# A change to a kernel

A Trainium2 kernel in Tile. Each change is traced through the code before it is run; then its result is given, and at the end why.

## The inputs

From the reference program:

~~~python
D_MODEL = 1024
BATCH = 1
SEQ = 256
DEPTH = 2
HEAD_DIM = 64
NA_HEADS = 8
GQA_Q_HEADS = 8
GQA_KV_HEADS = 2
GRID_W = 64
NA_WIN_ROWS = 8
NA_WIN_COLS = 16
SWA_WINDOW = 128
SWA_BLOCK = 128
ROPE_THETA = 10000.0
PEER_HEADS = 8
PEER_N_KEYS = 128
PEER_N_EXPERTS = PEER_N_KEYS * PEER_N_KEYS
PEER_TOPK = 16
PEER_KEY_DIM = 256
PEER_CHUNK = 128
N_BRANCH = 2
EPS = 1e-6
NA_WIDTH = NA_HEADS * HEAD_DIM
GQA_Q_WIDTH = GQA_Q_HEADS * HEAD_DIM
GQA_KV_WIDTH = GQA_KV_HEADS * HEAD_DIM
IN_SPLITS = (NA_WIDTH, 2 * NA_WIDTH, 3 * NA_WIDTH,
             3 * NA_WIDTH + GQA_Q_WIDTH,
             3 * NA_WIDTH + GQA_Q_WIDTH + GQA_KV_WIDTH,
             3 * NA_WIDTH + GQA_Q_WIDTH + 2 * GQA_KV_WIDTH)
IN_COLS = IN_SPLITS[-1] + N_BRANCH * D_MODEL
CTX_LEN = 256
D_MIX = D_MODEL
W_ATTN = D_MIX // 4
W_FOURIER = D_MIX // 4
W_CONV = D_MIX // 4
W_POOL = D_MIX // 4
N_Q_HEADS = W_ATTN // HEAD_DIM
N_KV_HEADS = 2
Q_PER_KV = N_Q_HEADS // N_KV_HEADS
N_FOURIER_HEADS = 4
def setup_inputs(seed=0):
    out = dict(first_inputs(seed))
    for name, value in second_inputs(seed + 1).items():
        if name != "x":
            out[name + "_2"] = value
    return out
def setup_inputs(seed=0):
    import zlib
    import numpy as np
    out = dict(_drawn_inputs(seed))
    spreads = {}
    factors = {'norm_mix': 6.101,
     'gate_bias': 8.0,
     'qk_norm': 7.759,
     'na_rpb': 3.153,
     'swa_sink': 8.0,
     'norm_ffn': 5.435,
     'g_norm1_2': 5.109,
     'g_norm2_2': 10.591,
     'q_norm_g_2': 8.0,
     'k_norm_g_2': 8.0,
     'conv_dw_b_2': 55.588,
     'conv_ln_g_2': 64.0,
     'conv_ln_b_2': 64.0,
     'pool_scale_2': 7.326}
    for name, (base, spread) in spreads.items():
        noise = np.random.default_rng([zlib.crc32(name.encode()), seed]).standard_normal(out[name].shape)
        drawn = base * np.exp(spread * noise) if base else spread * noise
        out[name] = __import__('jax').numpy.asarray(drawn.astype(out[name].dtype))
    for name, factor in factors.items():
        out[name] = (out[name] * factor).astype(out[name].dtype)
    return out
~~~

## The kernel

This version passes the check below. Parts that the changes do not touch are left out, as marked.

~~~python
from contextlib import ExitStack
import numpy as np
import concourse.bacc as bacc
import concourse.bass as bass
import concourse.tile as tile
from concourse import mybir
from concourse.bass_utils import run_bass_kernel_spmd
F32 = mybir.dt.float32
F32R = mybir.dt.float32r
F16 = mybir.dt.float16
I32 = mybir.dt.int32
U32 = mybir.dt.uint32
AF = mybir.ActivationFunctionType
OP = mybir.AluOpType
AX = mybir.AxisListType
PSUM = bass.MemoryType.PSUM
L = 2
D = 1024
S = 256
# ... lines 20 to 41 left out
def arrange(i):
# ... lines 43 to 61 left out
    a["qkg_col"] = np.concatenate([i["qk_norm"], i["qk_norm"]], axis=2).transpose(0, 2, 1)
# ... lines 63 to 101 left out
    wp = np.zeros((L, 128, 2, 128), f32)
# ... lines 103 to 121 left out
    for g, w in enumerate(WINDOWS):
        lo = np.clip(t - w // 2, 0, S)
        hi = np.clip(t - w // 2 + w, 0, S)
        for j in range(S):
            pm[g, lo[j]:hi[j], j] = 1.0 / (hi[j] - lo[j])
# ... lines 127 to 131 left out
class Stream:
    def __init__(self, tc, pool, raw, ahead):
        self.nc, self.pool, self.R, self.A = tc.nc, pool, raw, ahead
        self.plan, self.raw, self.done = [], {}, {}
        self.n_dma = self.n_split = self.n_take = 0
        self.kept = 0
    def add(self, key, ap, split=True, lo="v"):
        self.plan.append((key, ap, split, lo))
    def _dma(self):
        i = self.n_dma
        t = self.pool.tile([128, 1024], F32, tag="raw", name=f"raw{i}", bufs=self.R)
        self.nc.sync.dma_start(t, self.plan[i][1])
        self.raw[i] = t
        self.n_dma += 1
    def _split(self):
        i = self.n_split
        nc = self.nc
        _, _, split, lo_eng = self.plan[i]
        while self.n_dma <= i:
            self._dma()
        raw = self.raw.pop(i)
        if not split:
            self.done[i] = (raw, None)
        else:
            hi = self.pool.tile([128, 1024], F32R, tag="hi", name=f"hi{i}", bufs=self.A + 1)
            lo = self.pool.tile([128, 1024], F32R, tag="lo", name=f"lo{i}", bufs=self.A + 1)
            nc.scalar.activation(hi, raw, AF.Copy)
            eng = nc.gpsimd if lo_eng == "p" else nc.vector
            eng.tensor_tensor(lo, raw, hi.bitcast(F32), op=OP.subtract)
            self.done[i] = (hi, lo)
# ... lines 162 to 183 left out
class Tasks:
    def __init__(self):
        self.live, self.low = [], []
    def add(self, gen, low=False):
        (self.low if low else self.live).append(gen)
    def start(self, gen):
        if next(gen, self) is not self:
            self.live.append(gen)
    def tick(self, n=1):
        for _ in range(n):
            for gens in (self.live, self.low):
                for g in list(gens):
                    if next(g, gens) is gens:
# ... lines 197 to 200 left out
class Kernel:
    def __init__(self, ctx, tc, I, out):
        self.ctx, self.tc, self.nc, self.I, self.out = ctx, tc, tc.nc, I, out
# ... lines 204 to 206 left out
        self.wp = ent("wp", bufs=1)
        self.ps = ent("ps", bufs=1, space=PSUM)
# ... lines 209 to 222 left out
    def bank(self, tag, name=None):
        self.uid += 1
        return self.ps.tile([128, 512], F32, tag=tag, name=f"{name or tag}{self.uid}",
                            bufs={"a": 4, "b": 2, "c": 2}[tag])
    def small(self, pool, shape, dt, tag, bufs=2):
        self.uid += 1
        return pool.tile(shape, dt, tag=tag, name=f"{tag}{self.uid}", bufs=bufs)
# ... lines 230 to 235 left out
    def hilo(self, hi, lo, src, eng=None):
        self.nc.scalar.activation(hi, src, AF.Copy)
        (eng or self.nc.vector).tensor_tensor(lo, src, hi.bitcast(F32), op=OP.subtract)
    def mm3(self, ps, sh, sl, mh, ml, first, last):
        mm = self.nc.tensor.matmul
        mm(ps, sh, mh, start=first, stop=False)
        mm(ps, sh, ml, start=False, stop=False)
        mm(ps, sl, mh, start=False, stop=last)
# ... lines 244 to 255 left out
    def transpose(self, out, in_):
        self.nc.tensor.transpose(out, in_, self.ident)
    def load_gain(self, ap):
        self.nc.sync.dma_start(self.gain, self.row(ap, D))
    def norm_part(self, t, h, sq, x=None):
        if h == 0:
            self.nss[t] = self.small(self.cst, [128, 2], F32, "nss", 4)
        o = slice(h * 512, h * 512 + 512)
        x = self.xt[t // 2][:, t % 2, :] if x is None else x
        self.nc.scalar.activation(sq[:, o], x[:, o], AF.Square, accum_out=self.nss[t][:, h:h + 1])
    def norm_end(self, t, xn, gain=True, x=None):
        nc = self.nc
        x = self.xt[t // 2][:, t % 2, :] if x is None else x
# ... lines 269 to 272 left out
        for h in range(2):
            o = slice(h * 512, h * 512 + 512)
# ... lines 275 to 282 left out
    def norm_T(self, t, xn, tag="c"):
        hl = self.hl
        for h in range(2):
            ps = self.bank(tag)
# ... lines 287 to 289 left out
            ks, tt = slice(4 * h, 4 * h + 4), slice(t * 128, t * 128 + 128)
            self.hilo(hl[:, ks, 0, tt], hl[:, ks, 1, tt], v)
    def rope_tables(self, pool, which, gain, scale, name):
# ... lines 293 to 296 left out
        g = gain[:, None, :].to_broadcast([128, 2, 64])
# ... lines 298 to 307 left out
    def head_norm(self, pool, src, heads):
        nc = self.nc
        tt = src.shape[1]
        n = tt * heads
# ... lines 312 to 318 left out
        nc.vector.tensor_reduce(ss[:, :n], sv, axis=AX.X, op=OP.add)
        self.rpow(pool, rs[:, :n], ss[:, :n], n, 1.0 / 64)
        r4 = rs[:, :n].rearrange("p (t h) -> p t h", t=tt)[:, :, :, None].to_broadcast([128, tt, heads, 64])
# ... lines 322 to 326 left out
    def rotate(self, pool, qn, tables, which, dst):
# ... lines 328 to 332 left out
        cb = c[:, :, None, :].to_broadcast([128, tt, h, 64])
        sb = s[:, :, None, :].to_broadcast([128, tt, h, 64])
        for i, (x, y) in enumerate(self.halves(which)):
# ... lines 336 to 338 left out
    def pairs_T(self, src, dst, gain=None):
        nc = self.nc
        tt = src.shape[1]
        ps = self.bank("c")
# ... lines 343 to 346 left out
        if gain is None:
            nc.scalar.activation(dst, v, AF.Copy)
        else:
            nc.vector.tensor_scalar(dst, v, gain, None, op0=OP.mult)
    def plan_mixer(self, l):
        st, I = self.st, self.I
        for c in QKV:
            for s in range(4 if c < 4 else 2):
                if c < 4:
                    st.add(("qkv", l, c, s), I["w_qkv"][l, c, s], lo="p" if l == 0 and c == 3 and s < 2 else "v")
# ... lines 357 to 363 left out
        for b in ("na", "swa"):
            for h in range(4):
                st.add((b, l, h), I["w_" + b][l, h], lo="p" if b == "swa" else "v")
        for c in range(2):
            for s in range(4):
                st.add(("out", l, c, s), I["w_out"][l, c, s], lo="p" if c == 0 and s < 2 else "v")
    def proj_tok(self, hl, keys, n, tts, banks, tail=False, ks=None):
        kk = 1024 // n
        ns = len(keys)
        hold = ns if n == 256 else min(ns, self.st.A + 1) if tail else 0
        w = {}
        def run(j, s):
            ts = slice(tts[j] * 128, tts[j] * 128 + 128)
            wh, wl = w[s]
            for i in range(kk):
                k = (ks[s] if ks else s) * kk + i
                self.mm3(banks[j], hl[:, k, 0, ts], hl[:, k, 1, ts], wh[:, i, :], wl[:, i, :],
                         s == 0 and i == 0, s == ns - 1 and i == kk - 1)
        def take(s, held):
            w[s] = [z.rearrange("p (k c) -> p k c", c=n) for z in self.st.take(keys[s], held)]
        for s in range(ns - hold):
# ... lines 385 to 387 left out
            if s == ns - 1:
# ... lines 389 to 391 left out
        for s in range(ns - hold, ns):
            take(s, s - ns + hold)
            if n == 512:
                run(0, s)
        for j in range(len(tts)) if hold else ():
            if j or n == 256:
                for s in range(ns - hold, ns):
                    run(j, s)
                    if j == len(tts) - 1:
                        self.st.ahead(ns - 1 - s)
                        if s < ns - 1:
# ... lines 403 to 411 left out
    def halves2(self, tag):
        ps = self.bank(tag).rearrange("p (t c) -> p t c", t=2)
        return ps, [ps[:, 0, :], ps[:, 1, :]]
    def mixer(self, l):
        nc, I, tc = self.nc, self.I, self.tc
        with ExitStack() as es:
            big = es.enter_context(tc.tile_pool(name=f"mb{l}", bufs=1))
# ... lines 419 to 442 left out
            def post(c, t, ps):
                ts = slice(t * 128, t * 128 + 128)
                if c == 2:
                    nc.scalar.activation(va[:, t, :], ps, AF.Copy)
# ... lines 447 to 450 left out
                if c == 3:
# ... lines 452 to 454 left out
                    for _ in range(LAGM[0]):
                        yield
                for _ in range(LAGM[1]):
                    yield
                v = qn.rearrange("p t h d -> p (t h d)")
                pt = self.bank("c").rearrange("p (a t) -> p a t", a=4)
                for a in range(4):
                    self.transpose(pt[:, a, :], v[:, a * 128:(a + 1) * 128])
                dst = (qaT, kaT, None, qbT)[c][:, :, ts]
                if c == 3:
                    nc.scalar.activation(dst, pt, AF.Copy)
                else:
                    nc.vector.tensor_scalar(dst, pt, gcol[:, c:c + 1], None, op0=OP.mult)
            def post_kv(ps):
                nc.scalar.activation(vb, ps[:, :, 128:256], AF.Copy)
# ... lines 470 to 473 left out
                nc.scalar.activation(d[:, :, :, 1, :], d[:, :, :, 0, :], AF.Copy)
                for _ in range(LAGM[2]):
                    yield
                self.pairs_T(d.rearrange("p t h j d -> p t (h j d)"), kbT)
            bias = {}
            def bias_load(h):
                if h < 8:
                    bias[h] = self.small(wk, [128, 2, 256], F32, "nab", 4)
                    nc.gpsimd.dma_start(bias[h], I["na_bias"][l, :, h])
            for h in range(2):
                bias_load(h)
            def pair(b, a):
                hs = (2 * a, 2 * a + 1)
                sls = (slice(0, 64), slice(64, 128))
                n = 256 + b
                pvs = [self.bank("a").rearrange("p (t c) -> p t c", t=2) for _ in hs]
                for t in range(2):
                    for h, sl, pv in zip(hs, sls, pvs):
                        q = (qaT, qbT)[b][sl, a, :]
                        k = kaT[sl, a, :] if b == 0 else kbT[sl, h // 4, :]
                        nc.tensor.matmul(pv[:, t, :], q[:, t * 128:(t + 1) * 128], k, start=True, stop=True)
                ss = []
                for h, pv in zip(hs, pvs):
                    s = self.small(wk, [128, 2, 257], F32, "sc", 4)
                    if b == 0:
                        bias_load(h + 2)
                    nc.vector.tensor_tensor(s[:, :, :256], pv, bias.pop(h) if b == 0 else mask, op=OP.add)
                    if b:
                        nc.gpsimd.tensor_copy(s[:, :, 256], sink[:, h:h + 1].to_broadcast([128, 2]))
                    mx = self.small(wk, [128, 2], F32, "mx", 4)
                    den = self.small(wk, [128, 2], F32, "den", 4)
                    nc.vector.tensor_reduce(mx, s[:, :, :n], axis=AX.X, op=OP.max, negate=True)
                    for t in range(2):
                        nc.scalar.activation(s[:, t, :n], s[:, t, :n], AF.Exp, bias=mx[:, t:t + 1],
                                             accum_out=den[:, t:t + 1])
                    ss.append((s, den))
                for s, den in ss:
                    nc.vector.reciprocal(den, den)
                    for t in range(2):
                        nc.vector.tensor_scalar(s[:, t, :256], s[:, t, :256], den[:, t:t + 1], None, op0=OP.mult)
                for _ in range(4):
                    yield
                pts = []
                for s, _ in ss:
                    pw = self.bank("c").rearrange("p (k t) -> p k t", k=2)
                    for kt in range(2):
                        for t in range(2):
                            self.transpose(pw[:, kt, t * 128:(t + 1) * 128], s[:, t, kt * 128:(kt + 1) * 128])
                    pT = self.small(wk, [128, 2, 256], F32, "pT")
                    nc.scalar.activation(pT, pw, AF.Copy)
                    pts.append(pT)
                    yield
                o = self.bank("a")
                for kt in range(2):
                    for h, sl, pT in zip(hs, sls, pts):
                        v = va[:, kt, 64 * h:64 * h + 64] if b == 0 else vb[:, kt, 64 * (h // 4):64 * (h // 4) + 64]
                        nc.tensor.matmul(o[sl, :256], v, pT[:, kt, :], start=kt == 0, stop=kt == 1)
                self.hilo(oT[:, b, a, 0, :], oT[:, b, a, 1, :], o[:, :256])
            for n, c in enumerate(QKV):
                if n == 3:
                    self.condition()
                if c == 4:
                    ps, halves = self.halves2("b")
                    for _ in self.proj_tok(hl, [("kvb", l, s) for s in range(2)], 256, (0, 1), halves):
# ... lines 538 to 540 left out
                banks = [self.bank("a") for _ in range(2)]
                for y, _ in enumerate(self.proj_tok(hl, [("qkv", l, c, s) for s in range(4)], 512, (0, 1), banks)):
# ... lines 543 to 549 left out
            todo = [(0, a) for a in range(4)] + [(1, a) for a in range(4)]
            n = 0
            for ct in range(16):
                ps = self.bank("b")[:, :256]
                for _ in self.proj_T(ps, hl, ("gl", l, ct), 256):
                    self.bg.tick()
                    if n % 4 == 0 and todo:
                        self.bg.start(pair(*todo.pop(0)))
                    n += 1
                nc.scalar.activation(gt[:, ct, :], ps, AF.Tanh, bias=gb[:, ct:ct + 1], scale=0.5)
                self.mod_step(l)
            while todo:
                self.bg.start(pair(*todo.pop(0)))
                self.bg.tick(4)
            m0 = big.tile([128, 8, 256], F32, name="m0")
            for b, key in ((0, "na"), (1, "swa")):
                if b:
                    self.bg.drain()
                for h in range(4):
                    wh, wl = [z.rearrange("p (k c) -> p k c", k=4) for z in self.st.take((key, l, h))]
                    ps = self.bank("b")
                    for j in range(2):
                        cs = slice(j * 128, (j + 1) * 128)
# ... lines 573 to 576 left out
                    cs = slice(2 * h, 2 * h + 2)
# ... lines 578 to 584 left out
                    nc.scalar.activation(mT[:, cs, 0, :], m, AF.Copy, scale=0.5)
# ... lines 586 to 588 left out
            for c in range(2):
                banks = [self.bank("a") for _ in range(2)]
                for j in self.proj_tok(mT, [("out", l, c, s) for s in range(4)], 512, (0, 1), banks, tail=c == 1):
                    if j is not None:
                        xv = self.xt[0][:, j, c * 512:(c + 1) * 512]
                        nc.vector.tensor_tensor(xv, xv, banks[j], op=OP.add)
                        if c == 0:
                            xn.append(self.small(wk, [128, D], F32, "xn"))
# ... lines 597 to 606 left out
    def peer_order(self):
        o = [("d", 0), ("d", 1)]
        for b in range(NB):
            o.append(("u", b))
            if b + 2 < NB:
                o.append(("d", b + 2))
        return o
    def plan_peer(self, l):
        st, I = self.st, self.I
        for _ in range(sum(FILL)):
            self.plan_mod(l)
        for h in range(16):
            st.add(("pq", l, h), I["w_pq"][l, h], lo="p")
# ... lines 620 to 627 left out
        if ("m", l + 1) in self.stages:
            for _ in range(sum(FILLP)):
                self.plan_mod(l + 1)
    def peer(self, l):
        nc, I, tc = self.nc, self.I, self.tc
        with ExitStack() as es:
            if not self.chained:
                for _ in range(sum(FILL)):
# ... lines 636 to 639 left out
            big = es.enter_context(tc.tile_pool(name=f"pm{l}", bufs=1))
# ... lines 641 to 647 left out
            flat = [p.tile([128, max(e - o for o, e in BLK[i::2]) * TD], F32, name=f"gel{i}")
                    for i, p in enumerate((big, side))]
            gel = [z.rearrange("p (i t) -> p i t", t=TD) for z in flat]
            X = big.tile([128, 2, D], F32, name="X")
            xq = self.small(big, [128, D], F32, "gr", 6)
            for h in range(2):
                o = slice(512 * h, 512 * h + 512)
                nc.vector.scalar_tensor_tensor(xq[:, o], self.xt[0][:, 1, o], self.nrs[1], self.gain[:, o],
                                               op0=OP.mult, op1=OP.mult)
            for g in range(2):
                for z in range(2):
                    nc.scalar.dma_start(X[64 * z:64 * z + 64, g, :], xq[64 * g:64 * g + 64, :])
# ... lines 660 to 666 left out
            nc.vector.tensor_copy(iX, it[:, :, None].to_broadcast([128, 128, 16]))
# ... lines 668 to 676 left out
            T = {"i": big.tile([128, 128], F16, name="Ti"), "j": big.tile([128, 128], F16, name="Tj"),
# ... lines 678 to 684 left out
            def score(t, h, tag):
                q = q1.pop(h) if t else q0[:, h]
                ps = self.bank(tag)
# ... lines 688 to 692 left out
            def combine(t, h0):
                hs = slice(h0, h0 + 4)
# ... lines 695 to 698 left out
                nc.vector.tensor_tensor(cand[:, :, 0:16], v0[:, :, 0:1].to_broadcast([128, 4, 16]), v1, op=OP.add)
                nc.vector.tensor_tensor(cand[:, :, 16:72].rearrange("p h (a b) -> p h a b", a=7),
                                        v0[:, :, 1:8, None].to_broadcast([128, 4, 7, 8]),
                                        v1[:, :, None, 0:8].to_broadcast([128, 4, 7, 8]), op=OP.add)
                nc.vector.tensor_tensor(cand[:, :, 72:80], v0[:, :, 8:16], v1[:, :, 0:1].to_broadcast([128, 4, 8]),
# ... lines 704 to 723 left out
                for p in range(2):
                    eq = self.small(wk, [128, 4, 16, 16], F16, "eq", 1)
                    nc.vector.tensor_tensor(eq, rk[:, p, :, :, None].to_broadcast([128, 4, 16, 16]),
                                            f16[:, None, None, :].to_broadcast([128, 4, 16, 16]), op=OP.is_equal)
                    nc.vector.tensor_tensor(eq, eq, sif[:, :, p, None, :].to_broadcast([128, 4, 16, 16]), op=OP.mult)
                    yield
                    nc.vector.tensor_reduce(ij[:, p, t, hs], eq, axis=AX.X, op=OP.add)
                    yield
            def gates(t):
                e = self.small(wk, [128, 8, 16], F32, "ge", 1)
                d = self.small(wk, [128, 8], F32, "gd", 1)
                nc.vector.tensor_tensor(e, tp[:, t], tp[:, t, :, 0:1].to_broadcast([128, 8, 16]), op=OP.subtract)
                yield
                nc.scalar.activation(e, e, AF.Exp)
                yield
                nc.vector.tensor_reduce(d, e, axis=AX.X, op=OP.add)
                nc.vector.reciprocal(d, d)
                if not t:
                    nc.vector.tensor_scalar(d, d, 1024.0, None, op0=OP.mult)
                nc.vector.tensor_tensor(e, e, d[:, :, None].to_broadcast([128, 8, 16]), op=OP.mult)
                ready["e", t] = e.rearrange("p h k -> p (h k)")
            def routing():
# ... lines 746 to 754 left out
                rooms = [(slice(64 * g, 64 * g + 64), slice(64 * z, 64 * z + 64), g) for g in range(2) for z in range(2)]
# ... lines 756 to 768 left out
                for _ in range(2):
                    yield
                ps = self.bank("c")
# ... lines 772 to 784 left out
            def others():
# ... lines 786 to 789 left out
                def gather(kind, q):
                    rows = []
                    for g in range(2):
                        r = self.small(big, [128, D], F32, "gr", 6)
                        nc.gpsimd.indirect_dma_start(
                            out=r, out_offset=None, in_=I["rows"] if kind == "u" else up,
                            in_offset=bass.IndirectOffsetOnAxis(ap=idx[:, g, q:q + 1], axis=0))
                        rows.append(r)
                    return kind, q, rows
                def work(kind, q, rows):
                    if kind == "u":
                        for g, r in enumerate(rows):
                            nc.vector.tensor_tensor_reduce(out=r, in0=r, in1=X[:, g], scale=1.0, scalar=0.0,
                                                           op0=OP.mult, op1=OP.add, accum_out=dot[:, g, q:q + 1])
                        if q % BATCH == BATCH - 1:
                            assert "gs" in ready
                            v = slice(q + 1 - BATCH, q + 1)
# ... lines 807 to 809 left out
                    if not acc:
                        acc.extend(self.bank("a") for _ in range(4))
                    ss = []
                    for g in range(2):
                        s = self.small(big, [128, 64], F32, "S", 4)
                        nc.scalar.activation(s, m64, AF.Copy, scale=dot[:, g, q:q + 1])
                        ss.append(s)
                    for d in range(2):
                        for g, r in enumerate(rows):
# ... lines 819 to 821 left out
                for q in range(NQ):
                    seq.append(("v", q))
                    if q + BATCH + 1 < NQ:
                        seq.append(("u", q + BATCH + 1))
                flying, credit = [], 0
                for z in seq:
# ... lines 828 to 831 left out
                    flying.append(gather(*z))
# ... lines 833 to 838 left out
            def build(b, ticks):
# ... lines 840 to 845 left out
                def hots(t0):
                    ts = slice(t0, t0 + 16)
# ... lines 848 to 851 left out
                    nc.vector.tensor_tensor(oj, iX, T["j"][:, None, ts].to_broadcast([128, 128, 16]), op=OP.is_equal)
                    nc.vector.tensor_tensor(om, isl.to_broadcast([128, 16, IB]),
                                            T["i"][:, ts, None].to_broadcast([128, 16, IB]), op=OP.is_equal)
                    nc.vector.tensor_tensor(og, om[:, :, None].to_broadcast([128, 16, 2, IB]),
                                            T["g"][:, ts, :, None].to_broadcast([128, 16, 2, IB]), op=OP.mult)
# ... lines 857 to 859 left out
                for t0 in range(0, TD, 16):
                    (oj, og), nxt = nxt, hots(t0 + 16) if t0 + 16 < TD else None
                    for a in range(0, 16, tn):
# ... lines 863 to 866 left out
                        ps = self.bank("c")
# ... lines 868 to 878 left out
            for h in range(8):
                ps = self.bank("b")
                for p in range(2):
                    for _ in self.proj_T(ps[:, p * 256:(p + 1) * 256], hl, ("pq", l, 2 * h + p), 256):
# ... lines 883 to 887 left out
                nc.scalar.activation(qs, v[:, :, 128:], AF.Copy)
                nc.scalar.activation(q0[:, h], v[:, :, :128], AF.Copy)
# ... lines 890 to 894 left out
            def weights(c, b):
# ... lines 896 to 898 left out
                self.hilo(Wh, Wl, gel[b % 2][:, o:o + 2, :])
# ... lines 900 to 905 left out
            def up(Wh, Wl, i, wh, wl, first, last):
                for d in range(2):
                    ds = slice(d * 512, (d + 1) * 512)
                    self.mm3(acc[d], Wh[:, i], Wl[:, i], wh[:, ds], wl[:, ds], first, last)
            order = self.peer_order()
            for n, (kind, b) in enumerate(order):
                cb = range(BLK[b][0] // 2, BLK[b][1] // 2)
                if kind == "d":
                    for c in cb:
                        if b == 1 and bp is None and ("T" in ready or c == cb[0] + 6):
# ... lines 916 to 920 left out
                        ps = self.bank("b")
# ... lines 922 to 934 left out
                else:
                    if not acc:
                        acc.extend(self.bank("a") for _ in range(4))
# ... lines 938 to 941 left out
                    for c in cb:
# ... lines 943 to 952 left out
                        if c >= 62:
                            last.append((c, Wh, Wl))
# ... lines 955 to 995 left out
    def plan_block2(self, l):
        st, I = self.st, self.I
        cv = [(("cv", l, c), I["w_cv"][l, c]) for c in (0, 2, 1, 3)]
        tk = {c: [(("tk", l, c, s), I["w_tk"][l, c, s]) for s in range(2)] for c in range(4)}
        for n, (key, ap) in enumerate(cv + tk[1] + tk[0] + tk[2] + tk[3]):
            st.add(key, ap, lo="p" if n > 4 or l and n < 2 else "v")
        for c, s in self.out2_order(l):
            st.add(("out2", l, c, s), I["w_out2"][l, c, s], lo="p" if s != 2 else "v")
        for k0, k1 in FFP:
            for c in range(k0, k1):
                for i in (c, 22 + c):
                    st.add(("fi", l, i), I["w_fi"][l, i], lo="p" if i == 22 else "v")
            for c in range(2):
                for s in range(k0 // 2, k1 // 2):
                    st.add(("fo", l, c, s), I["w_fo"][l, c, s])
    def plan_mod(self, l):
        self.plan_turn[l] ^= 1
        for _ in range(2) if self.plan_turn[l] and self.mod_plan[l] < 48 else ():
# ... lines 1014 to 1018 left out
    def mod_step(self, l):
# ... lines 1020 to 1028 left out
        ws = []
        for h in range(2):
            self.st.kept = h
            ws.append(self.st.take(("mod", l, n + h))[0])
        if n % 16 == 0:
            self.mod_ps = self.bank("b" if l and n < 16 else "a")
        ps = self.mod_ps
        for q in range(4):
            nc.tensor.matmul(ps[32 * q:32 * q + 32, :], self.scz[:, k, :], ws[q // 2][:, q % 2 * 512:q % 2 * 512 + 512],
# ... lines 1038 to 1040 left out
        if n % 16 == 14:
            m = self.small(self.cst1, [128, 512], F32, "modr", 1)
            nc.scalar.activation(m, ps, AF.Copy)
            def ev():
                pt = self.bank("c")
                for s in range(4):
                    self.transpose(pt[:, s * 128:(s + 1) * 128], m[:, s * 128:(s + 1) * 128])
                v = pt.rearrange("p (s q z) -> p s q z", s=4, q=4)
# ... lines 1049 to 1063 left out
    def gate_rows(self, l, blk, tag):
        for c, g in enumerate(self.gate[:len(self.toks(l)) // 2]):
            for h in range(2):
                ps = self.bank(tag)
                for k in range(4):
                    z = blk * 8 + 4 * h + k
                    self.transpose(ps[:, k * 128:(k + 1) * 128],
                                   self.mod[l][:, c, z:z + 1].to_broadcast([128, 128]))
                self.nc.scalar.activation(g[:, h * 512:(h + 1) * 512], ps, AF.Copy)
# ... lines 1073 to 1075 left out
    def pair_T(self, l, i, v, xn, ys, tag="a"):
        nc, hl = self.nc, self.hl2
        gs, sh = self.gs[:, l, i, v], self.mod[l][:, v, 24 * i:24 * i + 8]
        ts = slice(v * 256, v * 256 + 256)
        for kp in range(4):
            ps = self.bank(tag).rearrange("p (k t) -> p k t", k=2)
# ... lines 1082 to 1086 left out
            for n in range(2):
# ... lines 1088 to 1090 left out
                else:
                    nc.scalar.activation(y[:, n], ps[:, n], AF.Identity, bias=sh[:, k:k + 1], scale=gs[:, k:k + 1])
            self.hilo(hl[:, 2 * kp:2 * kp + 2, 0, ts], hl[:, 2 * kp:2 * kp + 2, 1, ts], y,
# ... lines 1094 to 1108 left out
    def enter4(self, keys, mid):
        hl = self.hl2
        ps = [self.bank("bc"[i % 2]) for i in range(4)]
        ws = [[z.rearrange("p (k c) -> p k c", k=8) for z in self.st.take(key, i)] for i, key in enumerate(keys)]
        def run(i, v, ks):
            wh, wl = ws[i]
            ts = slice(v * 256, v * 256 + 256)
            for k in ks:
                self.mm3(ps[i][:, ts], wh[:, k, :], wl[:, k, :], hl[:, k, 0, ts], hl[:, k, 1, ts], k == 0, k == 7)
# ... lines 1118 to 1127 left out
    def enter(self, l, xn, ys):
# ... lines 1129 to 1133 left out
        for j in range(2):
            ps = self.bank("b").rearrange("p (i t) -> p i t", i=2)
            for i in range(2):
                for _ in self.proj_T(ps[:, i], self.hl2, ("cv", l, 2 * i + j), 256):
# ... lines 1138 to 1140 left out
                self.pre.append(ps[:, i])
# ... lines 1142 to 1146 left out
        nc, I, cst = self.nc, self.I, self.cst2
# ... lines 1148 to 1154 left out
    def block2(self, l):
        nc, I, tc = self.nc, self.I, self.tc
        tts = self.toks(l)
        with ExitStack() as es:
            big = es.enter_context(tc.tile_pool(name=f"lm{l}", bufs=1))
# ... lines 1160 to 1162 left out
            xn = [z[:, 0], z[:, 1]] + [self.small(wm, [128, D], F32, "p2") for _ in range(len(tts) - 2)]
            mid = lambda: list(self.pair_T(l, 1, 0, xn, self.room(wm)))
            if l == 0:
                ctx = iter(())
                for c in range(2):
                    banks = self.wide_banks(c, tts)
                    keys = [("out2", l, c, s) for s in OUT2]
                    for j in self.proj_tok(self.hl2, keys, 512, tts, banks, tail=c == 1, ks=OUT2):
                        if c == 0:
                            next(conv_out, None)
                        if j is None:
# ... lines 1174 to 1191 left out
        with ExitStack() as es:
            big = es.enter_context(tc.tile_pool(name=f"lf{l}", bufs=1))
            wf = es.enter_context(tc.tile_pool(name=f"lx{l}", bufs=2))
            self.ffn(l, big, wf, pre)
    def out2_x(self, l, wk, xn, conv_out):
        banks = [[self.bank("a") for _ in range(2)] for _ in range(2)]
        def run(t, c, s, w):
            ts = slice(t * 128, t * 128 + 128)
            wh, wl = [z.rearrange("p (k c) -> p k c", k=2) for z in w]
            for i in range(2):
                k = 2 * s + i
                self.mm3(banks[c][t], self.hl2[:, k, 0, ts], self.hl2[:, k, 1, ts], wh[:, i, :], wl[:, i, :],
# ... lines 1204 to 1210 left out
        for _ in conv_out:
            pass
        ws = [self.st.take(("out2", l, c, s), c) for c, s in order[6:]]
        for t in range(2):
            for c in range(2):
                run(t, c, OUT2[3], ws[c])
# ... lines 1217 to 1219 left out
    def wide_banks(self, c, tts):
        return [self.bank("a" if c == 0 else "bc"[j % 2]) for j in range(len(tts))]
    def gated_add(self, wk, ps, t, c):
        nc = self.nc
        cs = slice(c * 512, (c + 1) * 512)
# ... lines 1225 to 1228 left out
    def branches(self, l, big, wk):
        nc, I, hl = self.nc, self.I, self.hl2
        n = len(self.toks(l))
        tts = range(n)
        T = 128 * n
        ns = n // 2
# ... lines 1235 to 1248 left out
        qT = big.tile([128, 2, 2, 256], F32, name="q2T")
        kT = big.tile([128, 2, 512], F32, name="k2T")
        v2 = big.tile([128, 4, 128], F32, name="v2")
# ... lines 1252 to 1257 left out
        def gated(j, pa, pg):
            v = lambda z: z.rearrange("p (s t) -> p s t", s=ns)
            th = self.small(wk, [128, 512], F32, "f512")
            nc.scalar.activation(th[:, :T], pg, AF.Tanh, scale=0.5)
            nc.vector.scalar_tensor_tensor(glu[:, j, :ns, 15:271], v(th[:, :T]), 1.0, v(pa), op0=OP.add, op1=OP.mult)
        def taps():
            for i in range(62):
                w, j = i // 2, i % 2
                src, acc = glu[:, j, :ns, w:w + 256], cacc[:, j, :ns]
                if w == 0:
                    nc.vector.tensor_scalar(acc, src, dw[:, j, 0:1], dwb[:, j:j + 1], op0=OP.mult, op1=OP.add)
                else:
                    nc.vector.scalar_tensor_tensor(acc, src, dw[:, j, w:w + 1], acc, op0=OP.mult, op1=OP.add)
                if i % 3 == 2:
                    yield
        def conv_out():
            z = self.small(wk, [128, 2, 2, 512], F32, "f2048", 1)
            xc, sq = z[:, 0], z[:, 1]
            d = self.small(wk, [128, 4], F32, "vs")
            nc.scalar.activation(d[:, :1], dwb[:, 0:1], AF.Silu)
            for j in range(2):
                ps = self.bank("b")
                for k in range(2):
                    nc.tensor.matmul(ps[:, :T], center[:, k, j * 128:(j + 1) * 128],
                                     cacc[:, k, :ns].rearrange("p s t -> p (s t)"), start=k == 0, stop=k == 1)
                nc.scalar.activation(xc[:, j, :T], ps[:, :T], AF.Copy)
                nc.scalar.activation(sq[:, j, :T], ps[:, :T], AF.Square)
            yield
            pv = self.bank("c")
            for j in range(n):
                for k in range(2):
                    nc.tensor.matmul(pv[:, j * 128:(j + 1) * 128], sq[:, k, j * 128:(j + 1) * 128], self.ones,
                                     start=k == 0, stop=k == 1)
            vs = self.small(wk, [128, 4], F32, "vs")
            rs = self.small(wk, [128, 4], F32, "vr")
            nc.vector.tensor_copy(vs[:, :n], pv[:, :T].rearrange("p (j z) -> p j z", z=128)[:, :, 0])
            self.rpow(wk, rs[:, :n], vs[:, :n], n, 1.0)
            yield
            if l:
                yield
            pr = self.bank("c")
            for j in range(n):
                self.transpose(pr[:, j * 128:(j + 1) * 128], rs[:, j:j + 1].to_broadcast([128, 128]))
            for j in range(2):
                nc.vector.tensor_tensor(xc[:, j, :T], xc[:, j, :T], pr[:, :T], op=OP.mult)
                nc.scalar.activation(sq[:, j, :T], xc[:, j, :T], AF.Silu, bias=lnb[:, j:j + 1], scale=lng[:, j:j + 1])
            yield
            for j in range(2):
                ps = self.bank("b")
                for k in range(2):
                    nc.tensor.matmul(ps[:, :T], w_pw[:, k, j * 128:(j + 1) * 128], sq[:, k, :T],
                                     start=k == 0, stop=k == 1)
                self.hilo(hl[:, 4 + j, 0, :T], hl[:, 4 + j, 1, :T], ps[:, :T])
            yield
        def token_in(c, order, tag, tick, then):
            pairs = [self.halves2(tag) for _ in range(len(order) // 2)]
            keys = [("tk", l, c, s) for s in range(2)]
            for j in self.proj_tok(hl, keys, 256, order, [v for _, h in pairs for v in h]):
                if j is not None and j % 2:
                    then(j // 2, pairs[j // 2][0])
                tick()
        start_kv = lambda s, ps: self.bg.start(post_kv(s, ps))
        start_q = lambda s, ps: self.bg.start(post_q(s, ps))
        def post_kv(s, ps):
            nc.scalar.activation(v2[:, 2 * s:2 * s + 2, :], ps[:, :, 128:256], AF.Copy)
            kn = self.head_norm(wk, ps[:, :, 0:128], 2)
            yield
            kn = kn()
            d = self.small(wk, [128, 2, 2, 2, 64], F32, "r512", 1)
            if s == 0:
                nc.vector.tensor_tensor(d[:, :, :, 0, :], kn,
                                        qkg[:, 1, None, None, :].to_broadcast([128, 2, 2, 64]), op=OP.mult)
            else:
                self.rotate(wk, kn, tk, 1, d[:, :, :, 0, :])
            nc.scalar.activation(d[:, :, :, 1, :], d[:, :, :, 0, :], AF.Copy)
            for _ in range(LAG):
                yield
            self.pairs_T(d.rearrange("p t h j d -> p t (h j d)"), kT[:, :, 256 * s:256 * s + 256])
            posted.append(s)
        def post_q(s, ps):
            qn = self.head_norm(wk, ps, 4)
            yield
            qn = qn()
            r = self.small(wk, [128, 2, 4, 64], F32, "r512", 1)
            if s == 0:
                self.rotate(wk, qn, tq, 1, r)
            else:
                nc.vector.tensor_tensor(r, qn, gq[:, None, None, :].to_broadcast([128, 2, 4, 64]), op=OP.mult)
            for _ in range(LAG):
# ... lines 1347 to 1400 stand in the diff
                for j in range(2):
                    ps = self.bank("b")
                    for k in range(2):
                        nc.tensor.matmul(ps, u[:, 2 * s + k, j * 128:(j + 1) * 128], dn[:, k, :],
                                         start=k == 0, stop=k == 1)
                    nc.scalar.activation(z[:, j, :, s, :], ps.rearrange("p (c t) -> p c t", c=2), AF.Copy)
                yield
            y = self.small(wk, [128, 2, 512], F32, "f1024", 1)
            for j in range(2):
                ps = self.bank("b")
                for c in range(2):
                    nc.tensor.matmul(ps[:, :T], dd[:, c, :], z[:, j, c, :ns].rearrange("p s t -> p (s t)"),
                                     start=c == 0, stop=c == 1)
                nc.scalar.activation(y[:, j, :T], ps[:, :T], AF.Copy)
            yield
            for j in range(2):
                ps = self.bank("b")
                for k in range(2):
                    nc.tensor.matmul(ps[:, :T], w_f[:, k, j * 128:(j + 1) * 128], y[:, k, :T],
                                     start=k == 0, stop=k == 1)
                self.hilo(hl[:, 2 + j, 0, :T], hl[:, 2 + j, 1, :T], ps[:, :T])
            yield
        def pooling(u):
            y = self.small(wk, [128, 2, 2, 256], F32, "f1024", 1)
            for s in range(ns):
                ps = self.bank("b")
                for g in range(4):
                    o = ps[64 * (g % 2):64 * (g % 2) + 64, (g // 2) * 256:(g // 2) * 256 + 256]
                    for k in range(2):
                        nc.tensor.matmul(o, u[:, 2 * s + k, 64 * g:64 * g + 64], pm[:, k, g, :],
                                         start=k == 0, stop=k == 1)
                nc.scalar.activation(y[:, :, s, :], ps.rearrange("p (j t) -> p j t", j=2), AF.Copy)
                yield
            for j in range(2):
                ps = self.bank("b")
                nc.tensor.matmul(ps[:, :T], w_pl[:, j, :], y[:, j, :ns].rearrange("p s t -> p (s t)"),
                                 start=True, stop=True)
                hi = hl[:, 6 + j, 0, :T]
                nc.scalar.activation(hi, ps[:, :T], AF.Copy, scale=pls[:, j:j + 1])
# ... lines 1440 to 1452 stand in the diff
        self.bg.add(taps(), low=True)
        token_in(1, (2, 3, 0, 1), "a", tick, start_kv)
# ... lines 1455 to 1461 stand in the diff
        for s, a in late:
            self.hilo(*attn(s, a), qT[:, a, s, :])
        late = None
        work = [fourier(us[0]), pooling(us[1])]
        while pending or work or self.bg.live or self.bg.low:
            if work and next(work[0], self) is self:
                work.pop(0)
            tick_heads()
        out = conv_out()
        next(out)
        return out
    def ffn(self, l, big, wk, pre):
        nc, hl = self.nc, self.hl2
        tts = range(len(self.toks(l)))
        T = 128 * len(tts)
        ahead = iter(())
        if l == 0:
            xn = [self.small(wk, [128, D], F32, "xn", 4) for _ in range(4)]
        for k0, k1 in FFP:
            h = self.small(big, [128, 12, 2, 512], F32R, "ffh", 1)
            for c in range(k0, k1):
                if c == 4 and l == 0:
                    list(self.gate_rows(l, 5, "a"))
                ps = pre[2 * c:2 * c + 2]
                if not ps:
                    ps = [self.bank(z)[:, :T] for z in "bc"]
                    for i in range(2):
                        for _ in self.proj_T(ps[i], hl, ("fi", l, 22 * i + c), T):
                            pass
                a = self.small(wk, [128, 512], F32, "fa")
                nc.scalar.activation(a[:, :T], ps[0], AF.Silu)
                nc.vector.tensor_tensor(a[:, :T], a[:, :T], ps[1], op=OP.mult)
                self.hilo(h[:, c - k0, 0, :T], h[:, c - k0, 1, :T], a[:, :T])
            for c in range(2):
                banks = self.wide_banks(c, tts)
                keys = [("fo", l, c, s) for s in range(k0 // 2, k1 // 2)]
                end = k1 == 22
                for j in self.proj_tok(h, keys, 512, tts, banks, tail=end and c == 1):
                    if j is None:
                        next(ahead, None)
                        continue
                    t = tts[j]
                    if end and c and j == 2:
                        ahead = self.pair_T(l + 1, 0, 0, xn, self.room(wk))
                        next(ahead)
                        next(ahead)
                    self.gated_add(wk, banks[j], t, c)
                    if end and l == 0:
                        self.norm_part(t, c, xn[t])
                        if c:
                            self.norm_end(t, xn[t], False)
                    elif end:
                        cs = slice(c * 512, (c + 1) * 512)
                        nc.sync.dma_start(self.out[t * 128:(t + 1) * 128, cs], self.xt[0][:, t, cs])
        list(ahead)
        if l == 0:
            self.enter(1, xn, self.room(wk))
    def conditions(self):
        nc = self.nc
        self.cc = self.load("cc", self.I["cc"], [128, 8, 2], self.cst1, nc.sync)
        self.bmod = self.load("bmod", self.I["b_mod"], [128, L, 48], eng=nc.sync)
        self.rope = self.load("rope", self.I["rope"], [128, 4, 2, 64], eng=nc.sync)
        for i in range(2):
            nc.sync.dma_start(self.gn[:, i], self.I[f"g{i + 1}"])
        c = self.c2 = {}
        ld = lambda n, shape, ap: c.update({n: self.load(n, ap, shape, None, nc.sync)})
        ld("dw", [128, L, 2, 31], self.I["dw"])
        ld("qkg2", [128, L, 2, 64], self.row(self.I["qkg2"], L * 128))
        for n in ("dwb", "lng", "lnb", "pls"):
            ld(n, [128, L, 2], self.I[n])
        nc.gpsimd.tensor_scalar(c["dw"], c["dw"], 0.5, None, op0=OP.mult)
        self.scz = None
    def condition(self):
        if self.scz is None:
            self.scz = self.cst1.tile([128, 8, 32], F32, name="scz")
            self.nc.vector.memset(self.scz, 0.0)
            self.nc.scalar.activation(self.scz[:, :, 0:2], self.cc, AF.Silu)
    def run(self, stages):
        nc, I = self.nc, self.I
        self.stages = stages
        for n, (s, l) in enumerate(stages):
            if s == "b" and n == 0:
                for _, z in stages:
                    for _ in range(48):
                        self.plan_mod(z)
# ... lines 1547 to 1558 left out
        with self.tc.tile_pool(name="n0", bufs=1) as p:
# ... lines 1560 to 1562 left out
            if s == "b":
# ... lines 1564 to 1567 left out
                for _ in self.ctx_prep([p.tile([128, D], F32, name=f"cn{t}") for t in range(2)],
# ... lines 1569 to 1577 left out
        for n, (s, l) in enumerate(stages):
            if s == "b" and self.xt[1] is None:
# ... lines 1580 to 1590 left out
def emit(tc, I, out, stages=STAGES):
# ... lines 1592 to 1595 left out
    arrays, I = {}, {}
    for k, a in arrange({n: np.asarray(v) for n, v in inputs.items()}).items():
        arrays["in_" + k] = a
        I[k] = nc.dram_tensor("in_" + k, a.shape, mybir.dt.from_np(a.dtype), kind="ExternalInput").ap()
# ... lines 1600 to 1604 left out
~~~

## The check

Each version is built for the chip and then run in the instruction-level simulator with its race detector on. The run must end, and the outputs must be finite and agree with the reference within bounds. A version can fail by a data race, a semaphore race, a deadlock, NaN or inf, wrong values, a read of memory that it has not written, or a refusal by the build. The simulator fills memory that was never written with NaN and refuses most reads of bytes that still belong to an earlier tile. Tile gives a tile its slot at its first write; tiles of one tag take their slots in the order in which the code first writes them, while other ready work may be reordered; a deadlock over slots is found when the kernel is built.

## Change 1, to the kernel above

~~~diff
--- before.py
+++ after.py
@@ -1347,54 +1347,56 @@
                 yield
             self.pairs_T(r.rearrange("p t h d -> p t (h d)"), qT[:, :, s, :])
             posted.append(s)
-        outs, late = {}, []
+        late, turn = [], [0]
         def attn(s, a):
             ts = slice(256 * s, 256 * s + 256)
             return hl[:, a, 0, ts], hl[:, a, 1, ts]
-        def head(s, h):
-            hb = 64 * (h % 2)
-            sl = slice(hb, hb + 64)
+        def heads(s, a):
+            sls = slice(0, 64), slice(64, 128)
             nk = 4 if s == 0 else 2
-            p = self.small(wk, [128, 2, 512], F32, "p2")
-            mx = self.small(wk, [128, 2], F32, "mx2")
-            den = self.small(wk, [128, 2], F32, "den2")
+            n = nk * 128
+            pss = [[self.bank("a")[:, :n] for _ in sls] for _ in range(2)]
             for t in range(2):
-                ps = self.bank("a")
-                sc = ps[:, :nk * 128]
-                nc.tensor.matmul(sc, qT[sl, h // 2, s, t * 128:(t + 1) * 128], kT[sl, h // 2, :nk * 128],
-                                 start=True, stop=True)
-                nc.vector.tensor_reduce(mx[:, t:t + 1], sc, axis=AX.X, op=OP.max, negate=True)
-                nc.scalar.activation(p[:, t, :nk * 128], sc, AF.Exp, bias=mx[:, t:t + 1], accum_out=den[:, t:t + 1])
-            nc.vector.reciprocal(den, den)
+                for sl, ps in zip(sls, pss[t]):
+                    nc.tensor.matmul(ps, qT[sl, a, s, t * 128:(t + 1) * 128], kT[sl, a, :n], start=True, stop=True)
+            ws = [(self.small(wk, [128, 2, 512], F32, "p2"), self.small(wk, [128, 2], F32, "mx2", 4),
+                   self.small(wk, [128, 2], F32, "den2", 4)) for _ in sls]
             for t in range(2):
-                v = p[:, t, :nk * 128]
-                if h % 2:
-                    nc.gpsimd.tensor_tensor(v, v, den[:, t:t + 1].to_broadcast([128, nk * 128]), op=OP.mult)
-                else:
-                    nc.vector.tensor_scalar(v, v, den[:, t:t + 1], None, op0=OP.mult)
+                for ps, (p, mx, den) in zip(pss[t], ws):
+                    nc.vector.tensor_reduce(mx[:, t:t + 1], ps, axis=AX.X, op=OP.max, negate=True)
+                    nc.scalar.activation(p[:, t, :n], ps, AF.Exp, bias=mx[:, t:t + 1], accum_out=den[:, t:t + 1])
+            for j, (p, mx, den) in enumerate(ws):
+                nc.vector.reciprocal(den, den)
+                for t in range(2):
+                    if t:
+                        nc.gpsimd.tensor_tensor(p[:, t, :n], p[:, t, :n], den[:, t:t + 1].to_broadcast([128, n]), op=OP.mult)
+                    else:
+                        nc.vector.tensor_scalar(p[:, t, :n], p[:, t, :n], den[:, t:t + 1], None, op0=OP.mult)
             yield
             yield
-            pT = self.small(wk, [128, 4, 256], F32, "pT2", 1)
+            o = None
             for k0 in range(0, nk, 2):
-                pt = self.bank("c")
+                pTs = []
+                for p, _, _ in ws:
+                    pt = self.bank("c")
+                    for t in range(2):
+                        for kt in range(2):
+                            self.transpose(pt[:, kt * 256 + t * 128:kt * 256 + (t + 1) * 128],
+                                           p[:, t, (k0 + kt) * 128:(k0 + kt + 1) * 128])
+                    pT = self.small(wk, [128, 2, 256], F32, "pT2", 2)
+                    nc.scalar.activation(pT, pt.rearrange("p (k t) -> p k t", k=2), AF.Copy)
+                    pTs.append(pT)
+                yield
+                o = o or self.bank("a")
                 for kt in range(2):
-                    for t in range(2):
-                        self.transpose(pt[:, kt * 256 + t * 128:kt * 256 + (t + 1) * 128],
-                                       p[:, t, (k0 + kt) * 128:(k0 + kt + 1) * 128])
-                nc.scalar.activation(pT[:, k0:k0 + 2, :], pt.rearrange("p (k t) -> p k t", k=2), AF.Copy)
-            yield
-            if h % 2 == 0:
-                outs[s, h // 2] = self.bank("a")
-            o = outs[s, h // 2]
-            for kt in range(nk):
-                nc.tensor.matmul(o[sl, :256], v2[:, kt, 64 * (h // 2):64 * (h // 2) + 64], pT[:, kt, :],
-                                 start=kt == 0, stop=kt == nk - 1)
-            if h % 2:
-                if late is None:
-                    self.hilo(*attn(s, h // 2), o[:, :256])
-                else:
-                    nc.scalar.activation(qT[:, h // 2, s, :], o[:, :256], AF.Copy)
-                    late.append((s, h // 2))
+                    for sl, pT in zip(sls, pTs):
+                        nc.tensor.matmul(o[sl, :256], v2[:, k0 + kt, 64 * a:64 * a + 64], pT[:, kt, :],
+                                         start=k0 + kt == 0, stop=k0 + kt == nk - 1)
+            if late is None:
+                self.hilo(*attn(s, a), o[:, :256])
+            else:
+                nc.scalar.activation(qT[:, a, s, :], o[:, :256], AF.Copy)
+                late.append((s, a))
         def fourier(u):
             z = self.small(wk, [128, 2, 2, 2, 256], F32, "f2048", 1)
             for s in range(ns):
@@ -1440,13 +1442,14 @@
                 nc.vector.scalar_tensor_tensor(hl[:, 6 + j, 1, :T], ps[:, :T], pls[:, j:j + 1], hi.bitcast(F32),
                                                op0=OP.mult, op1=OP.subtract)
             yield
-        heads = [head(s, h) for s in range(ns) for h in range(4)]
+        todo = [heads(s, a) for s in range(ns) for a in range(2)]
         pending, posted = [], []
         def tick():
             self.bg.tick()
         def tick_heads():
             self.bg.tick()
-            if pending and len(posted) == 2 + ns:
+            turn[0] ^= 1
+            if turn[0] and pending and len(posted) == 2 + ns:
                 self.bg.start(pending.pop(0))
         for j in range(2):
             gated(j, self.pre[2 * j], self.pre[2 * j + 1])
@@ -1455,7 +1458,7 @@
         token_in(0, tts, "a", tick, start_q)
         loads()
         list(self.gate_rows(l, 2, "c"))
-        pending += heads
+        pending += todo
         for u, c in zip(us, (2, 3)):
             token_in(c, tts, "b", tick_heads,
                      lambda s, ps: nc.scalar.activation(u[:, 2 * s:2 * s + 2, :], ps, AF.Copy))
~~~

### Trace

1. Hunks in order.
 - `head(s, h)` becomes `heads(s, a)`, two query heads per generator. It takes four `"a"` banks (`pss`), two `p2` tiles (two slots), and `mx2`/`den2` with 4 slots each.
 - The scaling on GpSimd is now chosen by `t`, not by `h`.
 - `pT2` goes from one `[128, 4, 256]` tile to two `[128, 2, 256]` slots. Transposes go through tag `"c"`, two per `k0`. `o` is one `"a"` bank for both heads.
 - `outs` is gone and `turn` is new.
 - The list `heads` becomes `todo`. `tick_heads` starts a generator only on alternate calls.
 - `pending += todo`.

2. Score shapes. For s=0, `n` is 512: a matmul of `[64,128]` by `[64,512]` fills one 2 KiB bank. For s=1, `n` is 256. Operands are `qT[sl, a, s, ...]` and `kT[sl, a, :n]`; with a = h//2 and `sl` the half for h%2, these are the removed indices. `pairs_T` fills both halves of `kT` from the duplicated `d`. The start gate `len(posted) == 2 + ns` is kept, so every `qT`/`kT` piece is written in the code before any score.

3. Can the K=64 matmuls on rows 0-63 and 64-127 meet in one bank? The Trainium skill's PSUM page says that different row tiles may not write one bank at the same time. `pss` holds a separate bank for each `(t, sl)`, so the two row tiles always target different banks. Closed.

4. Output bank. `o[sl, :256]` takes K=128 matmuls for both heads, interleaved. sl 0:64 covers quadrants 0-1 and 64:128 covers quadrants 2-3. The skill's PSUM page makes the clearing of written-bits act per bank and quadrant, so one head's `start` leaves the other's partial sum alone. For s=0 each half sees k index 0,1,2,3, with start at 0 and stop at 3. For s=1 it sees 0,1. The group stays open over a yield, but nothing else writes that bank. The sums are intact.

5. Softmax data. `mx` column t is written by the reduce and read by the Exp; `den` column t comes from `accum_out`. Both columns exist before `reciprocal(den, den)`. `p[:, t, :n]` is written in full. Transposes read columns up to (k0+kt+1)*128: 512 for nk=4, 256 for nk=2, never past `n`. Each `pt` receives all four 128-column blocks before the 512-column copy. `v2[:, k0 + kt, 64 * a...]` matches the old value index. GpSimd touches only `p` and `den`, both SBUF, and multiplies a different `t` slice from VectorE's. No unwritten byte is read.

6. Timeline of generators. `bg.tick()` advances the live ones, then a start follows on odd turns.
 - T0: H1 runs scores and Exp.
 - T1: H1 does nothing.
 - T2: H1 does the k0=0 transposes and copies; H2 starts and names four `"a"` banks and two `p2`.
 - T3: H1 writes `o` (PV k0=0), then transposes k0=2; H2 idles.
 - T4: H1 does PV k0=2 and evacuates; H2 transposes k0=0; H3 starts.

7. Does T2/T3 close a slot cycle? H2's scores take all four `"a"` slots, first written before H1's `o`. They are released after H2's Exp, which needs `p2` slots. H1 holds both until its k0=2 transposes. Those transposes stand after PV k0=0 in the code, and PV k0=0 waits for an `"a"` slot. If issue were strictly in code order this would lock. However, the k0=2 transposes read only `p` and write `"c"` tiles; they do not depend on `o`. Tile may place ready work ahead of a first write that waits for a slot, and the order rule binds only tiles of one tag.

8. Are enough `"c"` slots available for that escape? The k0=0 `pt` tiles are copied to the two `pT2` slots, which frees both `"c"` slots. The k0=2 transposes of the first head fill one `"c"` and release its `p`. Those of the second fill the other and release the second `p`. Their copies must wait for `pT2`, held until PV k0=0, but the transposes themselves are complete. Both `p2` slots are then free, H2's Exps run, an `"a"` slot opens, `o` is written, PV k0=0 runs, `pT2` frees and the copies follow. With fewer than two `pT2` slots the chain would lock; at exactly two it clears.

9. Other `"c"` users in between? `gate_rows(l, 2, "c")` finishes in the code before `pending += todo`. `post_q` and `post_kv` have posted by the gate. The projections, `fourier` and `pooling` use `"b"`. `conv_out` comes after the loop has drained `bg.live`. None stands between H1's two transpose rounds.

10. Next trips. H3 at T4 comes after H1's evacuation of `o` in the code. H2's `o` at T5 comes after H3's four banks, and H2's k0=2 transposes again free `p2` through two `"c"` slots. H2's k0=0 `pT` tiles follow H1's k0=2 ones, which PV k0=2 into the already held `o` releases. For s=1 (H3, H4) the only transposes, at T6, stand before H4's start, so `p2` is free without the detour. For l=1, ns is 1 and `todo` has two entries, the H1/H2 case alone.

11. Does anything else hold an `"a"` bank? `token_in(1)` and `token_in(0)` use `"a"` and end in posted work. `mod_ps` may be an `"a"` bank over many steps, but no printed line of `branches` calls `mod_step`, and `gate_rows` already reads the finished modulation. The stage order is in left-out lines. No holder is visible.

12. Late results. While `late` is a list, `qT[:, a, s, :]` is overwritten by the output. Its readers are the scores of that same `(s, a)`, both heads, traced earlier, so Tile orders the write. Afterwards `late = None` sends the remaining ones to `hl[:, a, ...]` through `attn`, once the token projections that read `hl` are traced. Every `(s, a)` reaches `hl` once.

13. Space and names. `pT2` was 4096 bytes and is now 2 × 2048. `mx2` and `den2` add two padded 32-byte slots each, 128 bytes in all. `o = o or self.bank("a")` tests a tile for truth in the second round; nothing printed makes a tile false. `turn` is a list, so the closure can alter it, and the final `while` still starts a generator every second trip. `outs` has no reader left.

14. Weighing. Indices, bank flags and coverage close. The riskiest access is H1's first write of `o` behind H2's four `"a"` banks. It is closed by the k0=2 `self.transpose(pt...)` lines, which need only two free `"c"` slots and release `p2`. The remaining doubt is whether the scheduler brings those transposes ahead. The forecast is a pass.

Verdict before the run: it passes the check (chance of passing: 77 in 100).

### Result

The version deadlocked.

~~~text
DeadlockException: Deadlock detected!
Tile raw760_19438 (needed by I-19439, InstDMACopy from kernel.py::143) is waiting for a slot of tag 'raw' of pool 'wp' (bufs=6); all of that tag's slots are held by raw754_18872, raw755_18893, raw756_19035, raw757_19062, raw758_19216, raw759_19243.
Tile p22145_19356 (needed by I-19363, InstActivation from kernel.py::1367) is waiting for a slot of tag 'p2' of pool 'lv0' (bufs=2); all of that tag's slots are held by p22129_19257, p22132_19260.
Tile a2151_19400 (needed by I-19401, InstMatmult from kernel.py::1393) is waiting for a slot of tag 'a' of pool 'ps' (bufs=4); all of that tag's slots are held by a2141_19348, a2142_19349, a2143_19350, a2144_19351.
If the tiles on a line above must be live at the same time, raise bufs= for their tag or give some of them another tag.
  line 1604, in kernel: with tile.TileContext(nc) as tc:
~~~

## Trying a fix

Step 7 names this cycle: `p22145` waits on H1's `p22129` and `p22132`; H1's `o`, `a2151`, on H2's `a2141` to `a2144`. Its escape did not occur. The `raw` stall likely follows. The `yield` before `o` set it off; H1 must finish transposes and `o` before H2 starts, so that `yield` goes.

~~~diff
--- before.py
+++ after.py
@@ -1387,5 +1387,4 @@
                     nc.scalar.activation(pT, pt.rearrange("p (k t) -> p k t", k=2), AF.Copy)
                     pTs.append(pT)
-                yield
                 o = o or self.bank("a")
                 for kt in range(2):
~~~

Two yields remain. With starts on alternate calls, the tick that precedes H2's start runs H1 through both transpose rounds, `o` and its evacuation. Every wait for `p2`, `a`, `c` or `pT2` then points to earlier code. No tile grows. The remaining risk is a holder of an `a` bank in left-out lines; it looks small. Chance of passing: 87 in 100.

The patched version passed the check.

The pass confirms that deleting the `yield` before `o` cures the build's deadlock, `raw` wait included; the patched version was not run on a chip. That `raw` followed was inferred partly across left-out lines. "H1 must finish transposes and `o` before H2 starts" is too strong: finishing the transposes would do, with more `pT2` slots. Given up is the spacing between a round's transposes and its output matmuls; two heads per generator and alternate starts stay.

## Why change 1 failed

The rule, which the message shows at work, is that a tile waits for a slot of its tag, and a cycle of such waits stops the build. The removed `head` was protected in code order: it ended every transpose, its last reads of `p`, before its first matmul into `o`, and it took one `p2` tile, not both slots.

On a chip. The build stops while the instructions are being ordered, so no program exists and nothing reaches a chip.

The trace in hindsight. Step 7 went wrong. It found the cycle and wrote "If issue were strictly in code order this would lock", then dismissed it because "Tile may place ready work ahead of a first write that waits for a slot". That work may be reordered does not promise that these transposes will be. Step 8 built its release chain on that assumption, and step 10 repeated it as "H2's k0=2 transposes again free `p2`". Step 14 named the doubt yet called the access closed.

The printed code showed the danger: one generator takes both `p2` slots and all four `"a"` slots, and `o = o or self.bank("a")` stands inside the k0 loop before the last reads of `p`, behind a `yield` at which the next generator can start. No step listed as lost the old order, with both transpose rounds ahead of `o`. The timeline of step 6, the row-tile banks of step 3 and the separate output quadrants of step 4 hold on a recount. The patched version leaves the banks of step 3 and the quadrants of step 4 as they were and changes that timeline: the first generator ends at T2, before the second starts.

To carry over. When a rewrite makes interleaved generators fill every slot of two tags between them, check that each generator's last read of the one tag precedes, in code order, the next generator's first write in the other, or its own if that comes later. Where an engine's order is fixed, as under `manual_schedule`, an escape that needs the scheduler to hoist later work on that engine is not available.
